# A change to a kernel

A Trainium2 kernel in Tile. Each change is traced through the code before it is run; then its result is given, and at the end why.

## The inputs

From the reference program:

~~~python
D_MODEL = 2048
BATCH = 1
SEQ = 512
DEPTH = 1
CTX_LEN = 256
GRID_W = 64
D_MIX = D_MODEL
GLA_HEADS = 4
GLA_DK = 128
GLA_DV = 256
GLA_KW = GLA_HEADS * GLA_DK
GLA_VW = GLA_HEADS * GLA_DV
GATE_RANK = 16
GATE_NORM = 16.0
CHUNK = 64
CONV_W = D_MIX - GLA_VW
CONV_K = 3
FFN_HIDDEN = -(-8 * D_MODEL // (3 * 256)) * 256
IN_COLS = 2 * GLA_KW + 2 * GLA_VW + 2 * GATE_RANK + 3 * CONV_W
EPS = 1e-6
kernel_name = "hymba_style_gla_shortconv_flow_block"
_drawn_inputs = setup_inputs
def setup_inputs(seed: int = 0) -> dict:
    key = jax.random.key(seed)
    ks = jax.random.split(key, 24)
    nrm = lambda k, shape, s: jax.random.normal(k, shape, jnp.float32) * s
    D, L = D_MODEL, DEPTH
    return {
        "x": nrm(ks[0], (BATCH, SEQ, D), 1.0),
        "c": nrm(ks[1], (BATCH, D), 1.0),
        "ctx": nrm(ks[2], (BATCH, CTX_LEN, D), 1.0),
        "c_ctx": nrm(ks[3], (D,), 1.0),
        "w_mod": nrm(ks[4], (L, D, 6 * D), 0.5 * D ** -0.5),
        "b_mod": nrm(ks[5], (L, 6 * D), 0.01),
        "norm1_g": 1.0 + nrm(ks[6], (L, D), 0.05),
        "norm2_g": 1.0 + nrm(ks[7], (L, D), 0.05),
        "w_in": nrm(ks[8], (L, D, IN_COLS), D ** -0.5),
        "w_gate_f": nrm(ks[9], (L, GATE_RANK, GLA_KW), GATE_RANK ** -0.5),
        "b_gate_f": nrm(ks[10], (L, GLA_KW), 0.1),
        "w_gate_b": nrm(ks[11], (L, GATE_RANK, GLA_KW), GATE_RANK ** -0.5),
        "b_gate_b": nrm(ks[12], (L, GLA_KW), 0.1),
        "gla_norm_g": 1.0 + nrm(ks[13], (L, GLA_DV), 0.05),
        "conv_w": nrm(ks[14], (L, CONV_K, CONV_W), CONV_K ** -0.5),
        "w_out": nrm(ks[15], (L, D_MIX, D), D_MIX ** -0.5),
        "w_ffn_gate": nrm(ks[16], (L, D, FFN_HIDDEN), D ** -0.5),
        "w_ffn_up": nrm(ks[17], (L, D, FFN_HIDDEN), D ** -0.5),
        "w_ffn_down": nrm(ks[18], (L, FFN_HIDDEN, D), FFN_HIDDEN ** -0.5),
        "final_g": 1.0 + nrm(ks[19], (D,), 0.05),
    }
def setup_inputs(seed=0):
    import zlib
    import numpy as np
    out = dict(_drawn_inputs(seed))
    spreads = {}
    factors = {'ctx': 3.25,
     'c_ctx': 4.959,
     'b_mod': 3.826,
     'norm2_g': 3.762,
     'w_gate_f': 3.641,
     'b_gate_f': 8.0,
     'w_gate_b': 3.18,
     'b_gate_b': 8.0,
     'gla_norm_g': 7.403}
    for name, (base, spread) in spreads.items():
        noise = np.random.default_rng([zlib.crc32(name.encode()), seed]).standard_normal(out[name].shape)
        drawn = base * np.exp(spread * noise) if base else spread * noise
        out[name] = __import__('jax').numpy.asarray(drawn.astype(out[name].dtype))
    for name, factor in factors.items():
        out[name] = (out[name] * factor).astype(out[name].dtype)
    return out
~~~

## The kernel

This version passes the check below. Parts that the changes do not touch are left out, as marked.

~~~python
from contextlib import ExitStack
import concourse.bass as bass
import concourse.tile as tile
from concourse import mybir
from concourse._compat import with_exitstack
F32 = mybir.dt.float32
F32R = mybir.dt.float32r
U8 = mybir.dt.uint8
AF = mybir.ActivationFunctionType
ALU = mybir.AluOpType
P = 128
D = 2048
KD = D // P
SEQ = 512
CTX = 256
NX = SEQ // P
NCT = CTX // P
HEADS = 4
DK = 128
DV = 256
CHUNK = 64
GRID_W = 64
CONV_T = 8
FFN = 5632
HT = FFN // P
HALF = SEQ // 2
NB = 512
# ... lines 28 to 33 stand in the diff
C_G1, C_G2, C_BMOD, C_GLA, C_CONV = 0, 16, 32, 128, 130
NCOLS = 154
B_ID, B_ONE = range(2)
B_TRIF, B_TRIB, B_SUFF, B_SUFB, B_MF, B_MB, B_ONE16, B_SELX, B_SELC = range(9)
NID, NBLK = 2, 9
S_SEL, S_QUAD = 0, 2
NSM = 34
@with_exitstack
def tile_hybrid_block(
    ctx: ExitStack,
    tc: tile.TileContext,
    xT, cT, xr, ccol, crow, fgrow, cid, cst, sm, cols, gates,
    wsc, wsh, wm2, wk, wv, wl, wq, wg, wc, wo, wu, wd,
    out,
):
    nc = tc.nc
# ... lines 50 to 57 stand in the diff
        return xpool.tile([P, SEQ], dtype, tag="t", name="big")
    def bank(name="bank"):
        return pspool.tile([P, 512], F32, tag="g", name=name, bufs=5)
    def abank(name="abank"):
        return pspool.tile([P, 512], F32, tag="a", name=name, bufs=3)
    def banks6():
        return [abank("acc6") for _ in range(3)] + [bank("acc6") for _ in range(3)]
    def mm(o, l, r, start, stop):
        nc.tensor.matmul(o, l, r, start=start, stop=stop, skip_group_check=True)
    def mm3(o, l, r, start, stop):
        mm(o, l[1], r[0], start, False)
        mm(o, l[0], r[1], False, False)
        mm(o, l[0], r[0], False, stop)
    def sl(pair, *idx):
        return pair[0][idx], pair[1][idx]
    def split(hi, lo, src, eng=None):
        nc.scalar.copy(hi, src)
        (eng or nc.vector).tensor_tensor(lo, src, hi, op=ALU.subtract)
    def split_scaled(hi, lo, src, scale):
        nc.scalar.activation(hi, src, AF.Copy, scale=scale)
        nc.vector.scalar_tensor_tensor(lo, src, scale, hi.bitcast(F32), op0=ALU.mult, op1=ALU.subtract)
    def split_shifted(hi, lo, src, shift):
        nc.scalar.activation(hi, src, AF.Identity, bias=shift)
        nc.vector.scalar_tensor_tensor(lo, src, shift, hi.bitcast(F32), op0=ALU.add, op1=ALU.subtract)
    def load_raw(src):
        n = src.shape[-1]
        r = wpool.tile([P, 1024], F32, tag="raw", name="raw", bufs=4)
        nc.sync.dma_start(r[:, :n], src)
        return r[:, :n]
    def load_w(src, k, eng=None):
        r = load_raw(src)
        n = r.shape[-1]
        hi = wpool.tile([P, 1024], F32R, tag="whi", name="whi", bufs=3)
        lo = wpool.tile([P, 1024], F32R, tag="wlo", name="wlo", bufs=3)
        split(hi[:, :n], lo[:, :n], r, eng)
        return (hi[:, :n].rearrange("p (k n) -> p k n", k=k),
                lo[:, :n].rearrange("p (k n) -> p k n", k=k))
# ... lines 95 to 98 left out
    def rsqrt_of_sum(pool, s, scale, n):
        ms = pool.tile([P, n], F32, tag="rs_m", name="rs_m", bufs=2)
        t = pool.tile([P, n], F32, tag="rs_t", name="rs_t", bufs=2)
        r = pool.tile([P, n], F32, tag="rs_r", name="rs_r", bufs=2)
        nc.vector.tensor_scalar(ms, s, scale, EPS, op0=ALU.mult, op1=ALU.add)
        nc.scalar.activation(t, ms, AF.Sqrt)
        nc.vector.reciprocal(r, t)
        nc.vector.tensor_tensor(t, r, r, op=ALU.mult)
        nc.vector.tensor_tensor(t, t, ms, op=ALU.mult)
        nc.vector.tensor_scalar(t, t, -0.5, 1.5, op0=ALU.mult, op1=ALU.add)
        nc.vector.tensor_tensor(r, r, t, op=ALU.mult)
        return r
    def row_bcast(ps, pool, r):
        for tt in range(r.shape[-1]):
# ... lines 113 to 126 left out
    ident, ones, one16 = cidt[:, B_ID, :], cidt[:, B_ONE, :], cstt[:, B_ONE16, :]
    onecol = cidt[:, B_ONE, 0:1]
    selt = smt[:, S_SEL : S_SEL + 2]
    es_hc = ExitStack()
    hcpool = es_hc.enter_context(tc.tile_pool(name="hcpool", bufs=1, side="right"))
    ccolt = hcpool.tile([P, KD, 2], F32, name="ccolt")
    silsh = hcpool.tile([P, 2, KD, 32], F32, tag="lg", name="silsh")
    sil, shs = silsh[:, 0], silsh[:, 1]
    bsc1 = hcpool.tile([P, KD], F32, name="bsc1")
# ... lines 136 to 138 left out
    nc.scalar.activation(sil[:, 0, 2:4], sil[:, 0, 2:4], AF.Silu)
    nc.scalar.activation(sil[:, :, 0:2], ccolt, AF.Silu)
    def mod_cols(src, c0, n):
        pm = bank("pm")
        w = n * P
        nk = SEQ // w
        for k0 in range(0, KD, nk):
            r = big().rearrange("p (k n) -> p k n", n=w)
            nc.sync.dma_start(r, src[k0 : k0 + nk, :, c0 * P : c0 * P + w].rearrange("k p n -> p k n"))
            for kk in range(nk):
# ... lines 149 to 151 left out
        if src is wsc and c0 == 0:
            nc.sync.dma_start(smt, sm)
            nc.sync.dma_start(colt, cols)
            nc.vector.tensor_scalar(bsc1, colt[:, C_BMOD + KD : C_BMOD + 2 * KD], 1.0, None, op0=ALU.add)
            wk0.append(load_w(wk[0], 2))
        tm = hcpool.tile([P, 512], F32, tag="tm", name="tm", bufs=1)
        nc.scalar.copy(tm[:, :w], pm[:, :w])
        pc = bank("pc")
# ... lines 160 to 163 left out
    saccx, saccc = big(), big()[:, :CTX]
    sc_at, sc_n = {0: 1, 1: 1, 2: 2, 4: 2, 6: 2, 8: 2, 10: 2, 12: 2, 14: 2}, {}
    def scaled_chunk(i):
        if i in sc_at:
            pcs = mod_cols(wsc, i, sc_at[i])
            for c in range(sc_at[i]):
                gx = hcpool.tile([P, 2], F32, tag="gx", name="gx", bufs=4)
                nc.vector.tensor_scalar(gx, pcs[:, 2 * c : 2 * c + 2], bsc1[:, i + c : i + c + 1], col(C_G1 + i + c),
                                        op0=ALU.add, op1=ALU.mult)
                sc_n[i + c] = gx
        gx = sc_n[i]
        xt = big()
        nc.sync.dma_start(xt, xT[:, i, :])
        ct = big()[:, :CTX]
# ... lines 178 to 184 stand in the diff
            split_scaled(hi, lo, src, gx[:, q : q + 1])
            dst.append((hi, lo))
            if i == 0:
                nc.scalar.activation(acc, src, AF.Square)
            else:
                sq = hcpool.tile([P, n], F32, tag=f"sq{q}", name="sq", bufs=2)
                nc.scalar.activation(sq, src, AF.Square)
                nc.gpsimd.tensor_tensor(acc, acc, sq, op=ALU.add)
    accs = banks6()
    acck, accc = accs[:HEADS], accs[HEADS:]
    scaled_chunk(0)
    for i in range(KD):
        if i % 2 == 0:
            wkp = load_w(wk[i // 2], 2) if i else wk0[0]
        if i + 1 < KD:
            scaled_chunk(i + 1)
        for h in range(HEADS):
            mm3(acck[h], sl(wkp, ALL, i % 2, slice(h * P, h * P + P)), hx[i], i == 0, i == KD - 1)
        for tt in range(NCT):
            mm3(accc[tt], sl(hc[i], ALL, slice(tt * P, tt * P + P)), sl(wkp, ALL, i % 2), i == 0, i == KD - 1)
# ... lines 205 to 208 left out
        for tt in range(NX):
            nc.gpsimd.tensor_copy(maskt[:, d, tt * P : tt * P + P], cstt[:, B_MF + d, :])
    kT, kc = [], []
    for h in range(HEADS):
        kT.append(big())
        (nc.scalar.copy if h % 2 else nc.vector.tensor_copy)(kT[h], acck[h])
    for tt in range(NCT):
        kc.append(big())
        (nc.scalar.copy if tt % 2 else nc.vector.tensor_copy)(kc[tt], accc[tt])
    pss = bank("pss")
    for tt in range(NX):
        mm(pss[:, tt : tt + 1], tok(saccx, tt), onecol, tt == 0, True)
    for tt in range(NCT):
        mm(pss[:, NX + tt : NX + tt + 1], tok(saccc, tt), onecol, False, True)
    r6 = rsqrt_of_sum(hcpool, pss[:, : NX + NCT], 1.0 / D, NX + NCT)
    rbx, rbc = big(), big()[:, :CTX]
    for dst, r in ((rbx, r6[:, :NX]), (rbc, r6[:, NX:])):
        pr = bank("pr")
        row_bcast(pr, hcpool, r)
        nc.scalar.copy(dst, pr[:, : dst.shape[-1]])
    wlt = big()
    wl3 = wlt.rearrange("p (k n) -> p k n", n=32)
    vx = [[None, None] for _ in range(HEADS)]
    vc = [[None, None] for _ in range(NCT)]
    hraw = {}
    def shift_chunk(i):
        for n, h, rb, q in ((SEQ, hx[i], rbx, 0), (CTX, hc[i], rbc, 1)):
# ... lines 236 to 245 left out
    def stat(i, tt):
        if tt < NX:
            return sl(hx[i], ALL, slice(tt * P, tt * P + P))
        return sl(hc[i], ALL, slice((tt - NX) * P, (tt - NX) * P + P))
# ... lines 250 to 252 left out
    def lf_finish(pl, a, n):
        t = hcpool.tile([P, SEQ], F32, tag="lfs", name="lfs", bufs=1)
        nc.scalar.copy(t[:, :n], pl[:, :n])
        ps = bank("ps")
        mm(ps[:32, :n], smt[:, S_QUAD : S_QUAD + 32], t[:, :n], True, True)
        nc.scalar.copy(lfT[:32, a : a + n], ps[:32, :n])
# ... lines 259 to 261 left out
    pl = bank("pl")
    for i in range(KD):
        if i % 2 == 0:
            wvp = load_w(wv[0, i // 2], 2)
        for tt in range(NX + NCT):
            mm3(accv[tt], stat(i, tt), sl(wvp, ALL, i % 2), i == 0, i == KD - 1)
        if i % 4 == 3:
            pcs = mod_cols(wsh, i - 3, 4)
            for c in range(4):
                nc.vector.tensor_scalar(shs[:, i - 3 + c, 0:2], pcs[:, 2 * c : 2 * c + 2], col(C_BMOD + i - 3 + c),
                                        None, op0=ALU.add)
# ... lines 273 to 276 left out
    for tt in range(NX):
        for hh in range(2):
            if tt % 2 == 0:
                vx[hh][tt // 2] = xpool.tile([P, 2, DV], F32, tag="t", name="vx")
            nc.scalar.activation(vx[hh][tt // 2][:, tt % 2, :], accv[tt][:, hh * DV : hh * DV + DV], AF.Copy,
                                 scale=r6[:, tt : tt + 1])
    for tt in range(NCT):
        vc[tt][0] = big()
        nc.vector.tensor_scalar(vc[tt][0], accv[NX + tt], r6[:, NX + tt : NX + tt + 1], None, op0=ALU.mult)
    for h in range(HEADS):
        nc.vector.tensor_tensor(kT[h], kT[h], rbx, op=ALU.mult)
    nc.sync.dma_start(cbc, crow.partition_broadcast(P))
    nc.scalar.activation(cbc, cbc, AF.Silu)
    nmod, owed = [0], [0.0]
    def mod_some(n, last):
        owed[0] += n
        while owed[0] >= 1 and nmod[0] < last:
            j = nmod[0]
            for hf in range(2):
                w = load_raw(wm2[j][:, hf * 1024 : hf * 1024 + 1024])
                nc.vector.tensor_tensor_reduce(
                    out=w, in0=w, in1=cbc[:, hf * 1024 : hf * 1024 + 1024], scale=1.0, scalar=0.0,
# ... lines 299 to 305 stand in the diff
    def shares(i):
        if i == 0:
            sh_t["pl"] = bank("pl")
        pl, j = sh_t["pl"], 32 * (i % 4)
        for part in range(2):
            mm(pl[j : j + 32, :CTX], wl3[:, i, :], hc[i][part].bitcast(F32), i < 4 and part == 0, i >= 12 and part == 1)
        if i % 8 == 0:
            sh_t["pb"] = bank("pb")
        pb = sh_t["pb"]
        w = load_raw((wk if i < 8 else wv[0])[i % 8]).rearrange("p (k n) -> p k n", k=2)
# ... lines 316 to 319 left out
        if i % 8 == 7:
            t = hcpool.tile([P, SEQ], F32, tag="lfs", name="bs", bufs=1)
            nc.scalar.copy(t, pb)
            pbc = bank("pbc")
            mm(pbc, cstt[:, B_SELC, :], t, True, True)
            if i < 8:
                for tt in range(NCT):
                    nc.vector.scalar_tensor_tensor(kc[tt], kc[tt], r6[:, NX + tt : NX + tt + 1], pbc,
                                                   op0=ALU.mult, op1=ALU.add)
                pbk = bank("pbk")
# ... lines 330 to 333 left out
                for h in range(HEADS):
                    nc.vector.tensor_scalar(kT[h], kT[h], bk[:, 2 * h : 2 * h + 1], None, op0=ALU.add)
            else:
                for tt in range(NCT):
                    nc.vector.tensor_tensor(vc[tt][0], vc[tt][0], pbc, op=ALU.add)
                pbx = bank("pbx")
                mm(pbx, cstt[:, B_SELX, :], t, True, True)
                for hh in range(2):
                    for t2 in range(2):
                        for u in range(2):
                            v = vx[hh][t2][:, u, :]
                            nc.vector.tensor_tensor(v, v, pbx[:, hh * DV : hh * DV + DV], op=ALU.add)
    sh_t = {}
    accv = banks6()
    for i in range(KD):
        if i % 2 == 0:
            wvp = load_w(wv[1, i // 2], 2)
        for tt in range(NX + NCT):
            mm3(accv[tt], stat(i, tt), sl(wvp, ALL, i % 2), i == 0, i == KD - 1)
        if i < 4:
            shift_chunk(KD - 4 + i)
        if i < 5:
            lf_part(pl, KD - 5 + i)
        elif i == 5:
            lf_finish(pl, 0, SEQ)
# ... lines 359 to 364 stand in the diff
                vx[2 + hh][tt // 2] = xpool.tile([P, 2, DV], F32, tag="t", name="vx")
            nc.scalar.copy(vx[2 + hh][tt // 2][:, tt % 2, :], accv[tt][:, hh * DV : hh * DV + DV])
    for tt in range(NCT):
        vc[tt][1] = big()
        nc.vector.tensor_copy(vc[tt][1], accv[NX + tt])
    lf_finish(sh_t["pl"], SEQ, CTX)
    def log_gates(pool, tag, pzs, las):
        t = pool.tile([P, 2, 512], F32, tag=tag, name="lg")
        for i in range(2):
            nc.scalar.activation(t[:, i, :], pzs[i], AF.Abs)
        nc.scalar.activation(t, t, AF.Exp, scale=-1.0)
        nc.scalar.activation(t, t, AF.Ln, bias=onecol)
        for i in range(2):
            nc.vector.scalar_tensor_tensor(las[i], pzs[i], 0.0, t[:, i, :], op0=ALU.min, op1=ALU.subtract)
    def proj_units(acc, wsrc, x, units=(0, 1), part=ALL):
        for n, u in enumerate(units):
            w = load_w(wsrc[u], 8)
            for k in range(8):
                mm3(acc[:, part], sl(w, ALL, k), sl(x[8 * u + k], ALL, part), n == 0 and k == 0, n == 1 and k == 7)
            yield
    S0 = []
    q_t = {}
    def do_q(h):
        acc = abank("acc")
        yield from proj_units(acc, wq[h], hx)
        q_t[h] = big()
        nc.scalar.activation(q_t[h], acc, AF.Copy, scale=QSCALE)
    def do_ctx():
        las, kds = [], [[], []]
        for d in range(2):
            pzs = [bank("pzs") for _ in range(NCT)]
            for tt in range(NCT):
                mm(pzs[tt], lfT[:, SEQ + tt * P : SEQ + tt * P + P], gatet[:, d, :], True, True)
            las.append([big() for _ in range(NCT)])
            log_gates(hcpool, "lg", pzs, las[d])
            yield
        for d in range(2):
            for tt in range(NCT):
                pz = bank("pz")
# ... lines 404 to 407 left out
                tag, bufs = (("sq0", 2), (("lfs", "tm")[tt], 1))[d]
                e = hcpool.tile([P, 512], F32, tag=tag, name="kdc", bufs=bufs)
                nc.scalar.activation(e, pz, AF.Exp)
                nc.vector.tensor_tensor(e, e, kc[tt], op=ALU.mult)
                kds[d].append(e)
            yield
        S0[:] = [xpool.tile([P, 2, DV], F32, tag="t", name="s0") for h in range(HEADS)]
# ... lines 415 to 426 left out
    def do_g(h):
        for vh in range(2):
            acc = abank("acc")
# ... lines 430 to 434 left out
        for _ in stages:
            next(fill, None)
            mod_some(MOD_STEP, 64)
        for _ in fill:
# ... lines 439 to 442 left out
    gp = es_g.enter_context(tc.tile_pool(name="gp", bufs=1, side="right"))
# ... lines 444 to 450 left out
        for tt in range(NX):
# ... lines 452 to 456 left out
    def do_gla(h):
        pk = bank("pk")
        for tt in range(NX):
# ... lines 460 to 502 left out
        for step in range(NX):
# ... lines 504 to 509 left out
            if step < NX - 1:
# ... lines 511 to 513 left out
                for d in range(2):
                    sn = gp.tile([P, DV], F32, tag=f"s{d}", name="sn", bufs=2)
                    nc.vector.scalar_tensor_tensor(sn, S[d], dec[d][:, 1, tts[d] : tts[d] + 1],
                                                   pd[:, d * DV : d * DV + DV], op0=ALU.mult, op1=ALU.add)
                    S[d] = sn
            for d in range(2):
                mm(opart(tts[d]), tok(qe[d], tts[d]), smid[d], step == 0, False)
            yield
        for tt in range(NX):
            mm(opart(tt), tok(sc, tt), vpart(tt), False, tt % 2 == 1)
        on = gp.tile([P, NX, DV], F32, tag="on", name="on")
        ss = gp.tile([P, NX], F32, tag="ss", name="ss")
        for tt in range(NX):
            nc.scalar.activation(on[:, tt, :], opart(tt), AF.Square, accum_out=ss[:, tt : tt + 1])
        r = rsqrt_of_sum(gp, ss, 1.0 / DV, NX)
        for tt in range(NX):
            nc.scalar.activation(on[:, tt, :], opart(tt), AF.Copy, scale=r[:, tt : tt + 1])
        yield
        for vh in range(2):
            pt = bank("pt")
            for tt in range(NX):
                nc.tensor.transpose(tok(pt, tt), on[:, tt, vh * P : vh * P + P], ident)
            m = mix[2 * h + vh]
            nc.vector.scalar_tensor_tensor(m, pt, col(C_GLA + vh), m, op0=ALU.mult, op1=ALU.mult)
    def do_conv(c):
        acc = abank("acc")
        yield from proj_units(acc, wc[2, c], hx)
        xs = big()
        nc.scalar.copy(xs, acc)
        acc = abank("acc")
        yield from proj_units(acc, wc[1, c], hx)
        nc.vector.tensor_tensor(xs, xs, acc, op=ALU.mult)
        y = big()
        w = [col(C_CONV + j * CONV_T + c) for j in range(3)]
        nc.vector.tensor_scalar(y, xs, w[1], None, op0=ALU.mult)
        y3 = y.rearrange("p (r t) -> p r t", t=GRID_W)
        u3 = xs.rearrange("p (r t) -> p r t", t=GRID_W)
        nc.vector.scalar_tensor_tensor(y3[:, :, 1:], u3[:, :, :-1], w[0], y3[:, :, 1:], op0=ALU.mult, op1=ALU.add)
        nc.vector.scalar_tensor_tensor(y3[:, :, :-1], u3[:, :, 1:], w[2], y3[:, :, :-1], op0=ALU.mult, op1=ALU.add)
        acc = abank("acc")
        yield from proj_units(acc, wc[0, c], hx)
        nc.vector.tensor_tensor(y, y, acc, op=ALU.mult)
        mix[8 + c] = y
    weave(do_gates(), (None for g in (do_g(0), do_conv(0)) for _ in g))
    for h in range(HEADS):
        fill = [do_conv(c) for c in (2 * h, 2 * h + 1) if c]
        if h + 1 < HEADS:
            fill.insert(0, do_g(h + 1))
        if h + 2 < HEADS:
            fill.insert(0, do_q(h + 2))
        weave(do_gla(h), (None for g in fill for _ in g))
    mod_some(64, 64)
    mod_finish(0, 64)
    nc.vector.tensor_scalar(gsc2, modv[:, 32:48], 1.0, None, op0=ALU.add)
# ... lines 568 to 669 stand in the diff
        def added(name, tt0, c):
            def f(acc):
                for t in range(2):
                    nc.vector.tensor_tensor(s[name][t], s[name][t], acc[t], op=ALU.add)
                    take(tt0 + t, c, s[name][t], None)
            return f
        def direct(acc):
            for t in range(2):
                take(2 + t, 0, None, acc[t])
# ... lines 679 to 744 stand in the diff
                if kk:
                    nc.vector.tensor_scalar(dst[:, kk, :], src, gsc2[:, k : k + 1], modv[:, 16 + k : 17 + k],
                                            op0=ALU.mult, op1=ALU.add)
                else:
# ... lines 749 to 793 stand in the diff
        A = new_a(nk)
        pieces = []
        for u in range(nk // 2):
            ld = []
            for hf in range(2):
                for kh in range(2):
                    t = xpool.tile([P, 2, HALF], F32, tag="t", name="ar")
                    k = h0 + kh * nk + 2 * u
# ... lines 802 to 824 stand in the diff
                o = y[tt][d]
                x = big()
                nc.sync.dma_start(x, xnd[tt, :, d * NB : d * NB + NB])
                nc.vector.tensor_tensor(o, o, gt2b[d], op=ALU.mult)
# ... lines 829 to 847 stand in the diff
    i = np.arange(P)
    a, b = i[:, None], i[None, :]
    w = np.float32(1.0 / GATE_NORM)
    h = P // 2
    cid = np.zeros((P, NID, P), np.float32)
    cid[:, B_ID] = a == b
    cid[:, B_ONE] = 1.0
    blk = np.zeros((P, NBLK, P), np.float32)
# ... lines 856 to 871 left out
def _layout(np, inputs):
# ... lines 873 to 878 left out
    def blocks(w, k1, k2, cols):
        c1, w2, c2 = cols
        cut = lambda m, k, c: m.reshape(-1, P, m.shape[1])[k][:, :, c * NB : c * NB + NB]
        return np.stack([cut(m, k, c).reshape(-1, 2, P, NB).transpose(0, 2, 1, 3).reshape(-1, P, 2 * NB)
                         for k in (k1, k2) for m, c in ((w, c1), (w2, c2))])
    def colmaj(v):
        return v.reshape(-1, P).T
    x, cx, c, cc = f("x")[0], f("ctx")[0], f("c")[0], f("c_ctx")
    w_in, w_mod = f("w_in")[0], f("w_mod")[0]
    cid, blk, sm = _constants(np)
    cols = np.concatenate(
        [colmaj(f("norm1_g")[0]), colmaj(f("norm2_g")[0]), colmaj(f("b_mod")[0]),
         colmaj(f("gla_norm_g")[0])] + [colmaj(f("conv_w")[0][j]) for j in range(3)], axis=1)
    gates = np.zeros((33, 2, 512), np.float32)
    gates[0:16, 0] = f("w_gate_f")[0]
    gates[16:32, 1] = f("w_gate_b")[0]
    gates[32, 0] = f("b_gate_f")[0]
# ... lines 896 to 902 stand in the diff
        r1, r2 = list(range(h0, h0 + n)), list(range(h0 + n, h0 + 2 * n))
        wd += [blocks(wfd, r1, r2, (2 * p, wfd, 2 * p + 1)).reshape(-1, P, 2 * NB) for p in range(NBD // 2)]
        h0 += 2 * n
    wd = np.concatenate(wd)
    return {
        "xT": x.T.reshape(KD, P, SEQ).transpose(1, 0, 2),
        "cT": cx.T.reshape(KD, P, CTX).transpose(1, 0, 2),
        "xr": x.reshape(NX, P, D),
        "ccol": np.stack([colmaj(c), colmaj(cc)], axis=2),
        "crow": c,
        "fgrow": f("final_g")[None],
        "cid": cid, "cst": blk, "sm": sm, "cols": cols, "gates": gates,
        "wsc": w_mod[:, 2048:4096].reshape(KD, P, D),
        "wsh": w_mod[:, 0:2048].reshape(KD, P, D),
        "wm2": w_mod[:, 4096:].T.reshape(64, P, D),
        "wk": kpairs(w_in[:, 512:1024]),
        "wv": np.stack([kpairs(w_in[:, 1024:1536]), kpairs(w_in[:, 1536:2048])]),
        "wl": w_in[:, 3072:3104].reshape(KD, P, 32).transpose(1, 0, 2),
# ... lines 921 to 923 left out
        "wo": np.stack([blocks(wo, k1, k2, (2 * p, wo, 2 * p + 1)) for p in range(NBD // 2)]),
        "wu": np.stack([blocks(wfg, halves[0], halves[1], (j, wfu, j)) for j in range(NPU)]),
        "wd": wd,
    }
def kernel(**inputs):
    import numpy as np
    import concourse.bacc as bacc
    from concourse.bass_utils import run_bass_kernel_spmd
    nc = bacc.Bacc("TRN2", target_bir_lowering=False, num_devices=1, dynamic_dma_scratch_size=1024)
    arrays, args = {}, []
    for name, a in _layout(np, inputs).items():
# ... lines 935 to 941 stand in the diff
~~~

## The check

Each version is built for the chip and then run in the instruction-level simulator with its race detector on. The run must end, and the outputs must be finite and agree with the reference within bounds. A version can fail by a data race, a semaphore race, a deadlock, NaN or inf, wrong values, a read of memory that it has not written, or a refusal by the build. The simulator fills memory that was never written with NaN and refuses most reads of bytes that still belong to an earlier tile. Tile gives a tile its slot at its first write; tiles of one tag take their slots in the order in which the code first writes them, while other ready work may be reordered; a deadlock over slots is found when the kernel is built.

## Change 1, to the kernel above

~~~diff
--- before.py
+++ after.py
@@ -28,6 +28,7 @@
 NBD = D // NB
 NPU = FFN // NB
 GROUPS = (6, 6, 6, 4)
+MIX1, MIX2 = (8, 9, 10, 11, 0, 1, 2, 3), (12, 13, 4, 5, 14, 15, 6, 7)
 EPS = 1e-6
 GATE_NORM = 16.0
 QSCALE = DK ** -0.5
@@ -50,8 +51,9 @@
     ALL = slice(None)
     cpool = ctx.enter_context(tc.tile_pool(name="cpool", bufs=1))
     wpool = ctx.enter_context(tc.tile_pool(name="wpool", bufs=1))
-    xpool = ctx.enter_context(tc.tile_pool(name="xpool", bufs=72))
-    pspool = ctx.enter_context(tc.tile_pool(name="pspool", bufs=1, space=bass.MemoryType.PSUM))
+    xpool = ctx.enter_context(tc.tile_pool(name="xpool", bufs=56))
+    es_ps = ExitStack()
+    pspool = es_ps.enter_context(tc.tile_pool(name="pspool", bufs=1, space=bass.MemoryType.PSUM))
     es_ep = ExitStack()
     epool = es_ep.enter_context(tc.tile_pool(name="epool", bufs=1, side="right"))
     def big(dtype=F32):
@@ -178,7 +180,11 @@
         nc.sync.dma_start(ct, cT[:, i, :])
         for n, src, acc, dst, q in ((SEQ, xt, saccx, hx, 0), (CTX, ct, saccc, hc, 1)):
             if q == 0:
-                hi, lo = (xpool.tile([P, n], F32R, tag="t", name=name) for name in ("hhi", "hlo"))
+                if i % 2:
+                    both = wpool.tile([P, 2, n], F32R, tag="ch", name="hhl", bufs=8)
+                    hi, lo = both[:, 0, :], both[:, 1, :]
+                else:
+                    hi, lo = (xpool.tile([P, n], F32R, tag="t", name=name) for name in ("hhi", "hlo"))
             else:
                 both = xpool.tile([P, 2, n], F32R, tag="t", name="chl")
                 hi, lo = both[:, 0, :], both[:, 1, :]
@@ -299,7 +305,7 @@
                     op0=ALU.mult, op1=ALU.add, accum_out=modacc[:, j, hf : hf + 1])
             nmod[0] += 1
             owed[0] -= 1
-    MOD_STEP = 0.95
+    MOD_STEP = 0.7
     def mod_finish(a, b):
         nc.vector.tensor_tensor(modv[:, a:b], modacc[:, a:b, 0], modacc[:, a:b, 1], op=ALU.add)
         nc.vector.tensor_tensor(modv[:, a:b], modv[:, a:b], colt[:, C_BMOD + 32 + a : C_BMOD + 32 + b], op=ALU.add)
@@ -359,6 +365,7 @@
         else:
             for k in ((2 * i - 12, 2 * i - 11) if i < 12 else (i,)):
                 shares(k)
+        mod_some(1, 16)
     for tt in range(NX):
         for hh in range(2):
             if tt % 2 == 0:
@@ -568,102 +575,111 @@
     nc.vector.tensor_tensor(gsc2, gsc2, colt[:, C_G2 : C_G2 + KD], op=ALU.mult)
     es_g.close()
     es_ep.close()
-    fpool = ctx.enter_context(tc.tile_pool(name="fpool", bufs=1, side="right"))
+    fpool = ctx.enter_context(tc.tile_pool(name="fpool", bufs=1, side="right", reuse_waits="tile"))
+    es_ps.close()
+    ps2 = ctx.enter_context(tc.tile_pool(name="ps2", bufs=8, space=bass.MemoryType.PSUM, reuse_waits="tile"))
     A11, S1, S2, S4, S3, A12, A22 = range(7)
-    def f2k(name):
-        return fpool.tile([P, NB], F32, tag="e", name=name, bufs=8)
+    def bank8(name="bank8"):
+        return ps2.tile([P, 512], F32, tag="b", name=name)
+    def row2k(name):
+        return fpool.tile([P, NB], F32, tag="e", name=name, bufs=17)
     def new_a(nk):
         return [[None] * (nk // 2) for _ in range(7)]
     def a_unit(A, i, u):
         if A[i][u] is None:
             A[i][u] = tuple(xpool.tile([P, 2, HALF], F32R, tag="t", name=f"a{i}{p}") for p in "hl")
         return A[i][u]
-    def prep_a(A, pieces):
+    def prep_a(A, pieces, order=(A11, S1, S2, S4, S3, A12, A22), eng=None):
         tmp = {}
-        def put(n, i, src):
-            hi, lo = a_unit(A, i, pieces[n][0])
-            split(hi[:, pieces[n][1], :], lo[:, pieces[n][1], :], src)
+        tt = (eng or nc.vector).tensor_tensor
+        def put(u, sel, i, src):
+            hi, lo = a_unit(A, i, u)
+            split(hi[:, sel, :], lo[:, sel, :], src)
+        for i in order:
+            for u, sel, a11, a12, a21, a22 in pieces:
+                if i == S1:
+                    if u not in tmp:
+                        tmp[u] = xpool.tile([P, 2, HALF], F32, tag="t", name="s")
+                    tt(tmp[u][:, sel, :], a21(), a22(), op=ALU.add)
+                elif i == S2:
+                    tt(tmp[u][:, sel, :], tmp[u][:, sel, :], a11(), op=ALU.subtract)
+                elif i == S4:
+                    tt(tmp[u][:, sel, :], a12(), tmp[u][:, sel, :], op=ALU.subtract)
+                if i == S3:
+                    t = xpool.tile([P, 2, HALF], F32, tag="t", name="s3")[:, sel, :]
+                    tt(t, a11(), a21(), op=ALU.subtract)
+                    put(u, sel, i, t)
+                elif i in (S1, S2, S4):
+                    put(u, sel, i, tmp[u][:, sel, :])
+                else:
+                    put(u, sel, i, {A11: a11, A12: a12, A22: a22}[i]())
+            yield
+    ALL_STEPS = ("1", "5", "63", "7", "24")
+    def seven(A, wsrc, nk, after, steps=ALL_STEPS, before={}):
+        nu = nk // 2
         tt = nc.vector.tensor_tensor
-        for n, (u, sel, a11, a12, a21, a22) in enumerate(pieces):
-            put(n, A11, a11())
-        yield
-        for n, (u, sel, a11, a12, a21, a22) in enumerate(pieces):
-            if u not in tmp:
-                tmp[u] = xpool.tile([P, 2, HALF], F32, tag="t", name="s")
-            tt(tmp[u][:, sel, :], a21(), a22(), op=ALU.add)
-            put(n, S1, tmp[u][:, sel, :])
-        yield
-        for n, (u, sel, a11, a12, a21, a22) in enumerate(pieces):
-            t = tmp[u][:, sel, :]
-            tt(t, t, a11(), op=ALU.subtract)
-            put(n, S2, t)
-        yield
-        for n, (u, sel, a11, a12, a21, a22) in enumerate(pieces):
-            t = tmp[u][:, sel, :]
-            tt(t, a12(), t, op=ALU.subtract)
-            put(n, S4, t)
-        yield
-        for n, (u, sel, a11, a12, a21, a22) in enumerate(pieces):
-            t = xpool.tile([P, 2, HALF], F32, tag="t", name="s3")[:, sel, :]
-            tt(t, a11(), a21(), op=ALU.subtract)
-            put(n, S3, t)
-        yield
-        for n, (u, sel, a11, a12, a21, a22) in enumerate(pieces):
-            put(n, A12, a12())
-        yield
-        for n, (u, sel, a11, a12, a21, a22) in enumerate(pieces):
-            put(n, A22, a22())
-        yield
-    def seven(A, wsrc, nk, after, between=lambda n: None):
-        nu = nk // 2
-        chain = [None] * nu
-        tt = nc.vector.tensor_tensor
-        def raw(b, u):
-            return load_raw(wsrc(b, u))
-        def b11(u):
-            r = fpool.tile([P, 2 * NB], F32, tag="ch", name="ch", bufs=4)
-            nc.sync.dma_start(r, wsrc(0, u))
-            chain[u] = r
+        X, Y, Z, a, b = [], [], [], [None] * nu, [None] * nu
+        def held(bl, u):
+            r = wpool.tile([P, 2 * NB], F32, tag="ch", name="ch", bufs=8)
+            nc.sync.dma_start(r, wsrc(bl, u))
             return r
-        def t1(u):
-            tt(chain[u], raw(1, u), chain[u], op=ALU.subtract)
-            return chain[u]
-        def t2(u):
-            tt(chain[u], raw(3, u), chain[u], op=ALU.subtract)
-            return chain[u]
-        def t3(u):
-            r, r2 = raw(3, u), raw(1, u)
-            tt(r, r, r2, op=ALU.subtract)
-            return r
-        def t4(u):
-            tt(chain[u], raw(2, u), chain[u], op=ALU.subtract)
-            return chain[u]
-        X, Y, Z = [], [], []
-        plan = (
-            ("u1", A11, b11, X, abank, True), ("v", S1, t1, Y, bank, True), ("u2", S2, t2, X, None, False),
-            ("c12", S4, lambda u: raw(3, u), Y, None, False), ("u3", S3, t3, X, None, False),
-            ("c11", A12, lambda u: raw(2, u), Z, bank, True), ("c21", A22, t4, X, None, False),
-        )
-        for n, (name, i, src, acc, alloc, first) in enumerate(plan):
-            if first:
-                acc += [alloc("acc"), alloc("acc")]
+        def product(i, u, r, acc, first):
+            hi = wpool.tile([P, 1024], F32R, tag="whi", name="whi", bufs=3)
+            lo = wpool.tile([P, 1024], F32R, tag="wlo", name="wlo", bufs=3)
+            split(hi, lo, r)
+            if first and u == 0:
+                acc += [bank8("acc"), bank8("acc")]
+            for t in range(2):
+                for k in range(2):
+                    mm3(acc[t], sl(A[i][u], ALL, k, slice(t * P, t * P + P)),
+                        (hi[:, k * NB : k * NB + NB], lo[:, k * NB : k * NB + NB]),
+                        first and u == 0 and k == 0, u == nu - 1 and k == 1)
+        for step in steps:
+            if step in before:
+                before[step]()
             for u in range(nu):
-                r = src(u)
-                hi = wpool.tile([P, 1024], F32R, tag="whi", name="whi", bufs=3)
-                lo = wpool.tile([P, 1024], F32R, tag="wlo", name="wlo", bufs=3)
-                split(hi, lo, r)
-                for t in range(2):
-                    for k in range(2):
-                        mm3(acc[t], sl(A[i][u], ALL, k, slice(t * P, t * P + P)),
-                            (hi[:, k * NB : k * NB + NB], lo[:, k * NB : k * NB + NB]),
-                            first and u == 0 and k == 0, u == nu - 1 and k == 1)
-            after[name](acc)
-            between(n)
+                end = u == nu - 1
+                if step == "1":
+                    a[u] = held(0, u)
+                    product(A11, u, a[u], X, True)
+                    if end:
+                        after["u1"](X)
+                elif step == "5":
+                    b[u] = held(1, u)
+                    tt(a[u], b[u], a[u], op=ALU.subtract)
+                    product(S1, u, a[u], Y, True)
+                    if end:
+                        after["v"](Y)
+                elif step == "63":
+                    d = load_raw(wsrc(3, u))
+                    tt(a[u], d, a[u], op=ALU.subtract)
+                    product(S2, u, a[u], X, False)
+                    if end:
+                        after["u2"](X)
+                    product(S4, u, d, Y, False)
+                    tt(b[u], d, b[u], op=ALU.subtract)
+                    if end:
+                        after["c12"](Y)
+                elif step == "7":
+                    product(S3, u, b[u], X, False)
+                    if end:
+                        after["u3"](X)
+                else:
+                    c = load_raw(wsrc(2, u))
+                    if "2" in step:
+                        product(A12, u, c, Z, True)
+                        if end:
+                            after["c11"](Z)
+                    if "4" in step:
+                        tt(a[u], c, a[u], op=ALU.subtract)
+                        product(A22, u, a[u], X, False)
+                        if end:
+                            after["c21"](X)
     def sums(take):
         s = {}
         def copied(name):
             def f(acc):
-                s[name] = [f2k(name) for _ in range(2)]
+                s[name] = [row2k(name) for _ in range(2)]
                 for t in range(2):
                     nc.scalar.copy(s[name][t], acc[t])
             return f
@@ -679,66 +695,48 @@
         return {"u1": copied("u1"), "v": copied("v"), "u2": copied("u2"), "c12": added("u2", 0, 1),
                 "u3": added("v", 2, 1), "c11": added("u1", 0, 0), "c21": direct}
     def cols_to_row(a, name):
-        pt = bank("ptr")
+        pt = bank8("ptr")
         nc.tensor.transpose(pt[:KD, :P], modv[:, a : a + KD], ident)
-        t = fpool.tile([KD, P], F32, name=name)
+        t = row2k(name)[:KD, :P]
         nc.scalar.copy(t, pt[:KD, :P])
         row = tc.dram_tile([1, D], F32, name=name + "d")
-        nc.sync.dma_start(row.rearrange("a (k p) -> (a k) p", p=P), t)
+        nc.scalar.dma_start(row.rearrange("a (k p) -> (a k) p", p=P), t)
         return row
-    def bcast(row, d):
-        t = big()
-        nc.sync.dma_start(t, row[0, d * NB : d * NB + NB].partition_broadcast(P))
-        return t
+    def bcast(row, d, tile):
+        nc.sync.dma_start(tile, row[0, d * NB : d * NB + NB].partition_broadcast(P))
+        return tile
     gt1d, gt2d = cols_to_row(0, "gt1"), cols_to_row(48, "gt2")
     A = new_a(16 // 2)
     mx = lambda i, hf: (lambda: mix[i][:, hf * HALF : hf * HALF + HALF])
-    for _ in prep_a(A, [(k // 2, k % 2, mx(8 + k, 0), mx(k, 0), mx(8 + k, 1), mx(k, 1)) for k in range(8)]):
+    for _ in prep_a(A, [(n // 2, n % 2, mx(k, 0), mx(l, 0), mx(k, 1), mx(l, 1)) for n, (k, l) in enumerate(zip(MIX1, MIX2))]):
         pass
     xn = [[None] * NBD for _ in range(NX)]
     ssq = fpool.tile([P, NX, NBD], F32, name="ssq")
-    for p in range(NBD // 2):
-        gb = [bcast(gt1d, 2 * p + c) for c in range(2)]
-        for tt in range(NX):
-            for c in range(2):
-                xn[tt][2 * p + c] = big()
-                nc.sync.dma_start(xn[tt][2 * p + c], xr[tt, :, (2 * p + c) * NB : (2 * p + c) * NB + NB])
-        def take(tt, c, t, acc):
-            d = 2 * p + c
-            if t is None:
-                t = f2k("g21")
-                nc.vector.tensor_tensor(t, acc, gb[c], op=ALU.mult)
-            else:
-                nc.vector.tensor_tensor(t, t, gb[c], op=ALU.mult)
-            nc.vector.tensor_tensor(xn[tt][d], xn[tt][d], t, op=ALU.add)
-            nc.scalar.activation(t, xn[tt][d], AF.Square, accum_out=ssq[:, tt, d : d + 1])
-        seven(A, lambda b, u: wo[p, b, u], 8, sums(take))
     xnd = tc.dram_tile([NX, P, D], F32, name="xnd")
-    def row_scale(tt0, n):
+    def row_scale(ss, tt0, n):
         s = fpool.tile([P, n], F32, tag="ss", name="ss", bufs=2)
-        nc.vector.tensor_reduce(s, ssq[:, tt0 : tt0 + n, :], axis=mybir.AxisListType.X, op=ALU.add)
+        nc.vector.tensor_reduce(s, ss[:, tt0 : tt0 + n, :], axis=mybir.AxisListType.X, op=ALU.add)
         return rsqrt_of_sum(fpool, s, 1.0 / D, n)
-    raws = {}
-    def norm2(hf):
-        r = row_scale(2 * hf, 2)
-        xs = [[None] * NBD for _ in range(2)]
-        for d in (0, 1, 2, 3):
+    raws, xs = {}, {}
+    def norm2_scale(hf):
+        r = row_scale(ssq, 2 * hf, 2)
+        for d in range(NBD):
             for t in range(2):
-                src = xn[2 * hf + t][d]
-                nc.sync.dma_start(xnd[2 * hf + t, :, d * NB : d * NB + NB], src)
-                xs[t][d] = big()
-                if t:
-                    nc.vector.tensor_scalar(xs[t][d], src, r[:, t : t + 1], None, op0=ALU.mult)
+                xs[2 * hf + t, d] = big()
+                if (d + t) % 2:
+                    nc.vector.tensor_scalar(xs[2 * hf + t, d], xn[2 * hf + t][d], r[:, t : t + 1], None, op0=ALU.mult)
                 else:
-                    nc.scalar.activation(xs[t][d], src, AF.Copy, scale=r[:, t : t + 1])
+                    nc.scalar.activation(xs[2 * hf + t, d], xn[2 * hf + t][d], AF.Copy, scale=r[:, t : t + 1])
+    def norm2_back(hf):
         for u in range(8):
-            pt = bank("pt")
-            dst = xpool.tile([P, 2, HALF], F32, tag="t", name="h2")
+            pt = bank8("pt")
+            dst = row2k("h2") if hf else xpool.tile([P, SEQ], F32, tag="t", name="h2")
+            dst = dst.rearrange("p (k t) -> p k t", k=2)
             for kk in range(2):
                 k = 2 * u + kk
                 for t in range(2):
                     nc.tensor.transpose(pt[:, (2 * kk + t) * P : (2 * kk + t) * P + P],
-                                        xs[t][k // 4][:, k % 4 * P : k % 4 * P + P], ident)
+                                        xs[2 * hf + t, k // 4][:, k % 4 * P : k % 4 * P + P], ident)
             for kk in range(2):
                 k = 2 * u + kk
                 src = pt[:, kk * HALF : kk * HALF + HALF]
@@ -749,45 +747,75 @@
                     nc.scalar.activation(dst[:, kk, :], src, AF.Identity, scale=gsc2[:, k : k + 1],
                                          bias=modv[:, 16 + k : 17 + k])
             raws[hf, u] = dst
-    A = new_a(8)
-    norm2(0)
+    A2 = new_a(8)
     rw = lambda hf, u: (lambda: raws[hf, u])
-    gen = prep_a(A, [(u, ALL, rw(0, u), rw(0, 4 + u), rw(1, u), rw(1, 4 + u)) for u in range(4)])
-    next(gen)
+    gen = prep_a(A2, [(u, ALL, rw(0, u), rw(0, 4 + u), rw(1, u), rw(1, 4 + u)) for u in range(4)],
+                 (A11, A12, S1, S2, S4, S3, A22))
+    def half_a():
+        norm2_scale(0)
+        norm2_back(0)
+        next(gen)
+        next(gen)
+    for p in range(NBD // 2):
+        gb = [None, None]
+        def load_x(p=p, gb=gb):
+            for c in range(2):
+                gb[c] = bcast(gt1d, 2 * p + c, row2k("gb"))
+                for tt in range(NX):
+                    xn[tt][2 * p + c] = row2k("xn") if p == 0 else big()
+                    nc.sync.dma_start(xn[tt][2 * p + c], xr[tt, :, (2 * p + c) * NB : (2 * p + c) * NB + NB])
+        def take(tt, c, t, acc):
+            d = 2 * p + c
+            if t is None:
+                t = row2k("g21")
+                nc.vector.tensor_tensor(t, acc, gb[c], op=ALU.mult)
+            else:
+                nc.vector.tensor_tensor(t, t, gb[c], op=ALU.mult)
+            nc.vector.tensor_tensor(xn[tt][d], xn[tt][d], t, op=ALU.add)
+            nc.scalar.activation(t, xn[tt][d], AF.Square, accum_out=ssq[:, tt, d : d + 1])
+            nc.scalar.dma_start(xnd[tt, :, d * NB : d * NB + NB], xn[tt][d])
+        before = {"63": load_x}
+        if p:
+            before["7"] = half_a
+        seven(A, lambda b, u: wo[p, b, u], 8, sums(take), ("1", "5", "63", "2", "7", "4") if p else ALL_STEPS, before)
+    norm2_scale(1)
+    A = A2
     actd = tc.dram_tile([HT, P, SEQ], F32, name="actd")
     acts = {}
+    def half_b():
+        norm2_back(1)
+        for _ in gen:
+            pass
     def back(j, q):
-        pt = bank("pt")
+        pt = bank8("pt")
         for tt in range(NX):
             nc.tensor.transpose(tok(pt, tt), acts[j][tt][:, q * P : q * P + P], ident)
-        t = big()
+        t = row2k("at")
         nc.scalar.copy(t, pt)
-        nc.sync.dma_start(actd[4 * j + q], t)
+        nc.scalar.dma_start(actd[4 * j + q], t)
     for j in range(NPU):
         got = acts[j] = [None] * NX
         ups = {}
         def take(tt, c, t, acc):
             if c == 1:
                 ups[tt] = t
-                return
-            if t is None:
-                t = f2k("g21")
-                nc.scalar.activation(t, acc, AF.Silu)
+            elif t is None:
+                got[tt] = row2k("g21")
+                nc.scalar.activation(got[tt], acc, AF.Silu)
             else:
+                got[tt] = t
                 nc.scalar.activation(t, t, AF.Silu)
-            nc.vector.tensor_tensor(t, t, ups[tt], op=ALU.mult)
-            got[tt] = t
-        def between(n):
-            if j == 0 and n == 0:
-                norm2(1)
-                for _ in gen:
-                    pass
-            if j and n < 4:
-                back(j - 1, n)
-        seven(A, lambda b, u: wu[j, b, u], 8, sums(take), between)
+            if tt in ups and got[tt] is not None:
+                nc.vector.tensor_tensor(got[tt], got[tt], ups[tt], op=ALU.mult)
+        if j == 0:
+            steps, before = ("1", "2", "5", "63", "7", "4"), {"5": half_b}
+        else:
+            steps = ALL_STEPS
+            before = {s: (lambda q=q: back(j - 1, q)) for q, s in enumerate(("5", "63", "7", "24"))}
+        seven(A, lambda b, u: wu[j, b, u], 8, sums(take), steps, before)
     for q in range(4):
         back(NPU - 1, q)
-    y = [[big() for _ in range(NBD)] for _ in range(NX)]
+    y = [[row2k("y") for _ in range(NBD)] for _ in range(NX)]
     ssf = fpool.tile([P, NX, NBD], F32, name="ssf")
     h0 = w0 = 0
     for g, nk in enumerate(GROUPS):
@@ -802,23 +830,28 @@
                     nc.sync.dma_start(t, actd[k : k + 2, :, hf * HALF : hf * HALF + HALF].rearrange("k p t -> p k t"))
                     ld.append(lambda t=t: t)
             pieces.append((u, ALL, *ld))
-        for _ in prep_a(A, pieces):
+        for _ in prep_a(A, pieces, eng=nc.gpsimd):
             pass
         last = g == len(GROUPS) - 1
         if last:
-            gt2b = [bcast(gt2d, d) for d in range(NBD)]
+            gt2b = [bcast(gt2d, d, big()) for d in range(NBD)]
         for p in range(NBD // 2):
+            fast = last and p == 1
             def upd(tt0, c, new):
                 def f(acc):
                     for t in range(2):
                         o = y[tt0 + t][2 * p + c]
                         if g == 0 and new:
                             nc.scalar.copy(o, acc[t])
+                        elif fast:
+                            nc.vector.tensor_tensor(o, o, acc[t], op=ALU.add)
                         else:
-                            nc.vector.tensor_tensor(o, o, acc[t], op=ALU.add)
+                            s = big()
+                            nc.scalar.copy(s, acc[t])
+                            nc.gpsimd.tensor_tensor(o, o, s, op=ALU.add)
                         if last and not new:
                             finish_block(tt0 + t, 2 * p + c)
-                    if last and p == 1 and c == 0 and not new:
+                    if fast and c == 0 and not new:
                         finish_rows(tt0)
                 return f
             def finish_block(tt, d):
@@ -829,19 +862,18 @@
                 nc.vector.tensor_tensor(o, o, x, op=ALU.add)
                 nc.scalar.activation(x, o, AF.Square, accum_out=ssf[:, tt, d : d + 1])
             def finish_rows(tt0):
-                s = fpool.tile([P, 2], F32, tag="ss", name="ss", bufs=2)
-                nc.vector.tensor_reduce(s, ssf[:, tt0 : tt0 + 2, :], axis=mybir.AxisListType.X, op=ALU.add)
-                r = rsqrt_of_sum(fpool, s, 1.0 / D, 2)
+                r = row_scale(ssf, tt0, 2)
                 for t in range(2):
                     for d in range(NBD):
                         o = y[tt0 + t][d]
                         nc.vector.scalar_tensor_tensor(o, o, r[:, t : t + 1], fgb[d], op0=ALU.mult, op1=ALU.mult)
                         nc.sync.dma_start(out[tt0 + t, :, d * NB : d * NB + NB], o)
-            if last and p == 1:
-                fgb = [bcast(fgrow, d) for d in range(NBD)]
+            if fast:
+                fgb = [bcast(fgrow, d, big()) for d in range(NBD)]
             seven(A, lambda b, u: wd[w0 + b * (nk // 2) + u], nk, {
                 "u1": upd(0, 0, True), "v": upd(2, 1, True), "u2": upd(0, 1, True), "c12": upd(0, 1, False),
-                "u3": upd(2, 1, False), "c11": upd(0, 0, False), "c21": upd(2, 0, g == 0)})
+                "u3": upd(2, 1, False), "c11": upd(0, 0, False), "c21": upd(2, 0, g == 0)},
+                ("1", "5", "63", "2", "7", "4") if fast else ALL_STEPS)
             w0 += 2 * nk
         h0 += 2 * nk
 def _constants(np):
@@ -896,7 +928,7 @@
     gates[32, 1] = f("b_gate_b")[0]
     conv = w_in[:, 3104:]
     wo, wfg, wfu, wfd = f("w_out")[0], f("w_ffn_gate")[0], f("w_ffn_up")[0], f("w_ffn_down")[0]
-    k1, k2 = list(range(8, 16)), list(range(8))
+    k1, k2 = list(MIX1), list(MIX2)
     halves = list(range(8)), list(range(8, 16))
     wd, h0 = [], 0
     for n in GROUPS:
@@ -935,7 +967,7 @@
         arrays[name] = np.ascontiguousarray(a)
         args.append(nc.dram_tensor(name, a.shape, mybir.dt.from_np(a.dtype), kind="ExternalInput").ap())
     args.append(nc.dram_tensor("out", (NX, P, D), F32, kind="ExternalOutput").ap())
-    with tile.TileContext(nc) as tc:
+    with tile.TileContext(nc) as tc, tc.manual_schedule(engines={mybir.EngineType.SP}):
         tile_hybrid_block(tc, *args)
     r = run_bass_kernel_spmd(nc, [arrays], core_ids=[0])
     return np.ascontiguousarray(r.results[0]["out"]).reshape(1, SEQ, D)
~~~

### Trace

1. The diff, hunk by hunk.
- New lists MIX1 and MIX2.
- xpool falls from 72 to 56 slots of 2 KiB. pspool moves into its own ExitStack.
- Odd hx chunks move to a wpool tag "ch" (4 KiB, bufs=8).
- MOD_STEP becomes 0.7, and `mod_some(1, 16)` enters the second v loop.
- fpool gets tag "e" with 17 slots. pspool closes, and ps2 opens with 8 banks of tag "b".
- prep_a becomes an order-driven loop. seven becomes five or six steps with held a/b tiles in "ch".
- cols_to_row and bcast take "e" or given tiles. Row stores move to the ACT queue. Norm2 is split, and its first half is woven into p=1 of the output projection.
- The FFN-up loop uses `before`. The down loop uses gpsimd adds and a fast last pass.
- The layout uses MIX1/MIX2 for wo, and SP is scheduled manually.

2. Does the hx move fit? Odd i = 1, 3, ..., 15 gives eight "hhl" tiles against bufs=8. They take 16 tiles out of xpool, and xpool loses exactly 16 slots. Until the convolutions finish, hx is live either way, so the early phases keep their old xpool margin. `both[:, 0, :]` is the form that the chl tiles already use. This closes.

3. Does the left-side space grow? Before: 72 x 2 = 144 KiB, plus raw 16, whi 12 and wlo 12, which is 184 KiB. After: 112 + 40 + 32 = 184 KiB. fpool: "e" was 16 KiB, "ch" 16 KiB, and gt1 and gt2 512 bytes each; now "e" is 34 KiB, so it grows by about 1 KiB. The cpool sizes are left out, so the total cannot be formed.

4. Is the algebra of seven kept? Step "5" makes a = B1 - B0. Step "63" makes a = B3 - a and, after the S4 product with d, b = B3 - b. Step "4" makes a = B2 - a. These are the old t1, t2, t3 and t4. X accumulates A11, S2, S3, A22 in the old order; Y takes S1 then S4; Z takes A12. `first and u == 0 and k == 0` starts each bank once. Moving "2" before "7" touches only Z. Layout `k1, k2 = list(MIX1), list(MIX2)` matches the zip in the pieces. Values agree.

5. Does added mod_some read anything unwritten? cbc is loaded and put through Silu before the loop. Sixteen trips add 16, capped at 16, and `mod_some(64, 64)` finishes the 64 before `mod_finish(0, 64)`. This closes.

6. Do the "e" slots suffice at p=0? Step 1 writes u1 (2), step 5 writes v (2), load_x writes gb (2) and xn (8), and u2 adds 2: 16 of 17. The g21 pair comes after u2, v and u1 are done with. At p=1, xn of p=0 keeps 8 and the new xn is in xpool, again about 16. This fits.

7. Does xpool hold the A set of the output projection? `A = new_a(16 // 2)` gives 4 units, seven operands and a pair each: 56 tiles of one slot. Each is read at p=0 and again at p=1, because both calls are `seven(A, lambda b, u: wo[p, b, u], ...)`. So A11 is released only after step "1" of p=1.

8. Where do the 16 mix tiles live? `y = big()` puts mix[8..15] in xpool. The making of mix[0..7] is left out, but they are read after es_g and es_ep close. Putting 16 KiB more in the persistent left pools would give 200 KiB, and the old fpool's 33 KiB would bring it to 233, above the 224 KiB per partition that the Trainium skill's SBUF page gives. So they too are in xpool.

9. Run prep_a by slots, in the order A11, S1, S2, S4, S3, A12, A22.
- Start: mix 16. A11 makes 24. S1 makes 32 plus tmp 4. S2 and S4 make 52. tmp is then released: 48.
- S3, piece 0: t makes 49, the subtract is the last read of mix[8] (both its halves), hi and lo come, t goes. Each unit takes 2 and frees 2 mix tiles, so the wave ends at 48: five operands (40) and the eight MIX2 tiles.
- A12 adds 8: 56. Nothing is freed, since a22 is `mx(l, 1)`, the other half of the same mix[l] that A12 read.
- A22, unit 0: `split(hi[:, sel, :], ...)` needs a new slot for hi. All 56 are held. mix[12] can go only after its A22 split has read it, and that split must first write hi and lo.

10. Could some other tile be released first? The only candidates are A tiles, the earliest being A11 after p=1 step "1". Could that step run before A22 exists? A held "ch" slot may be had from b of p=0, and two banks are left for X. But each product needs whi and wlo, bufs=3, first written in code order. Step "24" of p=0 writes them as A12 u0, A22 u0, A12 u1, A22 u1, A12 u2, A22 u2, A12 u3, A22 u3, then p=1. The A22 products cannot run, so A22 u0, u1 and u2 keep all three whi slots. A12 u3 gets none, and p=1 step "1" stands behind it. So A11 stays held.

11. Does reordering help? Other ready work may move, but first writes in tag "t" and tag "whi" follow the code. The cycle is: A22 hi waits for a slot; the MIX2 tiles wait for the A22 splits; the A11 tiles wait for p=1; p=1 waits for whi; whi waits for A22 products. The old 72 slots left room: 56 + 8 = 64. The shortage is two slots.

12. Remaining places. FFN-up's A2 is allocated as old A tiles leave, but is reached only after the cycle. The gpsimd adds in the down loop take `s = big()` copied from PSUM by ACT, so GpSimd reads only SBUF. The new ACT-queue stores are of plain dtype.

13. Weighing: the slot cycle at A22 unit 0 holds on every schedule and is found when the kernel is built, before any run. The 1 KiB growth of fpool is an unproven alternative. The forecast is a deadlock over xpool slots.

Verdict before the run: it deadlocks (chance of passing: 8 in 100).

### Result

The version deadlocked.

~~~text
DeadlockException: Deadlock detected!
Tile a6h_6052 (needed by I-6054, InstTensorCopy from kernel.py::76) is waiting for a slot of tag 't' of pool 'xpool' (bufs=56); all of that tag's slots are held by a0h_5864, a0h_5870, a0h_5876, a0h_5882, a0l_5865, a0l_5871, a0l_5877, a0l_5883, a1h_5890, a1h_5899, a1h_5908, a1h_5917, a1l_5891, a1l_5900, a1l_5909, a1l_5918, a2h_5925, a2h_5933, a2h_5941, a2h_5949, a2l_5926, a2l_5934, a2l_5942, a2l_5950, a3h_5957, a3h_5965, a3h_5973, a3h_5981, a3l_5958, a3l_5966, a3l_5974, a3l_5982, a4h_5990, a4h_6000, a4h_6010, a4h_6020, a4l_5991, a4l_6001, a4l_6011, a4l_6021, a5h_6028, a5h_6034, a5h_6040, a5h_60 [cut]
Tile whi_6599 (needed by I-6601, InstTensorCopy from kernel.py::76) is waiting for a slot of tag 'whi' (without tag= or offset=, a tile's tag is its name) of pool 'wpool' (bufs=3); all of that tag's slots are held by whi_6511, whi_6546, whi_6581.
Tile ch_6789 (needed by I-6790, InstDMACopy from kernel.py::624) is waiting for a slot of tag 'ch' (without tag= or offset=, a tile's tag is its name) of pool 'wpool' (bufs=8); all of that tag's slots are held by ch_6134, ch_6652, ch_6672, ch_6690, ch_6708, ch_6730, ch_6751, ch_6770.
If the tiles on a line above must be live at the same time, raise bufs= for their tag or give some of them another tag.
  line 970, in kernel: with tile.TileContext(nc) as tc, tc.manual_schedule(engines={mybir.EngineType.SP}):
~~~

## Trying a fix

Step 9 found this fault: a6h_6052 is the hi of A22 unit 0, refused under bufs=56, the xpool line's new count. The holder list is cut inside a5; 48 A tiles plus eight MIX2 tiles fill it. The whi and ch lines follow, as step 10 explains for whi.

~~~diff
--- before.py
+++ after.py
@@ -708,4 +708,8 @@
     gt1d, gt2d = cols_to_row(0, "gt1"), cols_to_row(48, "gt2")
     A = new_a(16 // 2)
+    for k in MIX2[6:]:
+        t = row2k("mx")
+        nc.vector.tensor_copy(t, mix[k])
+        mix[k] = t
     mx = lambda i, hf: (lambda: mix[i][:, hf * HALF : hf * HALF + HALF])
     for _ in prep_a(A, [(n // 2, n % 2, mx(k, 0), mx(l, 0), mx(k, 1), mx(l, 1)) for n, (k, l) in enumerate(zip(MIX1, MIX2))]):
~~~

Moving mix[6] and mix[7], likely xpool tiles, to tag "e" leaves 48 + 6 = 54 before A22. Units 0 to 2 each reach 56 and release two mix tiles; unit 3 ends at 56. The two "e" tiles go before p=0 needs 16 of 17. No pool grows. A stray live xpool tile, or a total space overflow that the deadlock hid, remains the risk; success is likelier. Chance of passing: 77 in 100.

The patched version passed the check.

The run confirms the slot count of the try: with two sources in tag "e", the version builds and passes the simulator's check; it was not run on a chip. That mix[6] and mix[7] sat in xpool rests on left-out lines, as the try's "likely" says. The patch cures the fault. It gives up no line of the change, but adds two VectorE copies and leaves no spare xpool slot at the end of A22.

## Why change 1 failed

The rule that decides, from the stated check, is that a tile takes its slot at its first write, in code order for its tag. A split therefore needs room for its outputs while its source is still held. The kernel before the change ran the waves in the same order; its `bufs=72` protected them, since in code order they need 58 slots at most.

On a chip. The build stops while the instructions are being ordered, so no program exists and nothing reaches a chip.

The trace in hindsight. The forecast was right. Steps 9 and 10 decided it. In step 11, "56 + 8 = 64" sets all 56 A tiles beside all eight MIX2 tiles, which is an upper bound and fits the 72 slots. In code order each A22 unit takes two slots and frees two mix tiles, so 58 are enough, which agrees with the same step's "shortage is two slots". Step 8 rests on left-out lines: mix[0..7] in xpool is inferred by exclusion, though a full tag beyond 48 A slots fits it. Step 3's open space doubt is settled: the patched version keeps `bufs=17` and the 56 slots and was built.

To carry over. When a change cuts the bufs of a Tile tag, or keeps more of its tiles live, count the live tiles at each first write, and note whether the sources free their slots only after the new tile has taken one. A full tag is only a wait where some holder can be released without that write; it is a deadlock where none can.
